# A change to a kernel

A Trainium2 kernel in Tile. Each change is traced through the code before it is run; then its result is given, and at the end why.

## The inputs

From the reference program:

~~~python
D_MODEL = 1024
BATCH = 1
SEQ = 256
DEPTH = 2
N_META = 16
GRID_W = 64
Q_BLOCK = 128
HEAD_DIM = 64
A_HEADS = D_MODEL // 256
A_VDIM = 2 * HEAD_DIM
B_HEADS = D_MODEL // 128
B_KV_HEADS = 2
C_HEADS = D_MODEL // 64
C_KV_HEADS = 2
WINDOW = 128
D_FF = 4 * D_MODEL
REL_BUCKETS = 32
REL_MAX_DIST = 128
REL_HEADS = A_HEADS + C_HEADS
ROPE_THETA = 10000.0
ROPE_AXIS_DIM = HEAD_DIM // 2
EPS = 1e-6
NEG_INF = -1e30
N_EVEN = (DEPTH + 1) // 2
N_ODD = DEPTH // 2
A_Q = A_HEADS * 2 * HEAD_DIM
A_K = A_HEADS * 2 * HEAD_DIM
A_V = A_HEADS * A_VDIM
B_Q = B_HEADS * HEAD_DIM
B_K = B_KV_HEADS * HEAD_DIM
B_V = B_KV_HEADS * HEAD_DIM
EVEN_SPLITS = (A_Q, A_Q + A_K, A_Q + A_K + A_V, A_Q + A_K + A_V + B_Q, A_Q + A_K + A_V + B_Q + B_K)
EVEN_IN = A_Q + A_K + A_V + B_Q + B_K + B_V
EVEN_MIX = A_HEADS * A_VDIM + B_HEADS * HEAD_DIM
C_Q = C_HEADS * HEAD_DIM
C_K = C_KV_HEADS * HEAD_DIM
ODD_SPLITS = (C_Q, C_Q + C_K)
ODD_IN = C_Q + 2 * C_K
ODD_MIX = C_HEADS * HEAD_DIM
def setup_inputs(seed=0):
    out = dict(first_inputs(seed))
    for name, value in second_inputs(seed + 1).items():
        if name != "x":
            out[name + "_2"] = value
    return out
def setup_inputs(seed=0):
    import zlib
    import numpy as np
    out = dict(_drawn_inputs(seed))
    spreads = {}
    factors = {'qk_norm': 2.93,
     'sinks': 8.0,
     'kv_norm_2': 4.58,
     'attn_norm_2': 8.0,
     'router_group_b_2': 6.098,
     'router_expert_b_2': 8.0}
    for name, (base, spread) in spreads.items():
        noise = np.random.default_rng([zlib.crc32(name.encode()), seed]).standard_normal(out[name].shape)
        drawn = base * np.exp(spread * noise) if base else spread * noise
        out[name] = __import__('jax').numpy.asarray(drawn.astype(out[name].dtype))
    for name, factor in factors.items():
        out[name] = (out[name] * factor).astype(out[name].dtype)
    return out
~~~

## The kernel

This version passes the check below. Parts that the changes do not touch are left out, as marked.

~~~python
import math
from contextlib import ExitStack
import concourse.bass as bass
import concourse.tile as tile
from concourse import mybir
from concourse._compat import with_exitstack
F32 = mybir.dt.float32
F32R = mybir.dt.float32r
BF16 = mybir.dt.bfloat16
I32 = mybir.dt.int32
AF = mybir.ActivationFunctionType
ALU = mybir.AluOpType
AX = mybir.AxisListType
P = 128
D = 1024
DC = D // P
NM = 16
S = 256
# ... lines 19 to 24 left out
NG, NE, DE = 4, 4, 512
# ... lines 26 to 29 left out
for _n in GAINS:
    SMALL[_n] = (_c, _c + DC)
    _c += DC
for _n, _w in (("subln", 1), ("qn", 1), ("kn", 1), ("sinks", 32), ("lam", 256),
               ("wr0", DC * 20), ("wr1", DC * 20), ("br0", 20), ("br1", 20)):
# ... lines 35 to 37 left out
GAIN_W = DC * len(GAINS)
CONST = {}
_c = 0
for _n, _w in (("ident", P), ("bones", P), ("cosb", T), ("sinb", T)):
    CONST[_n] = (_c, _c + _w)
    _c += _w
CONST0_W = _c
for _n, _w in (("mlow", P), ("mhigh", P), ("causal", P), ("tri", P), ("iota", S), ("w4", 8),
               ("cosm", S), ("sinm", S)):
    CONST[_n] = (_c, _c + _w)
    _c += _w
CONST1_W = _c
for _n, _w in (("cosr", S), ("sinr", S), ("decay", 4 * 3 * P)):
    CONST[_n] = (_c, _c + _w)
    _c += _w
CONST_W = _c
@with_exitstack
def fused_model_kernel(ctx: ExitStack, tc: tile.TileContext, A, out, upto="end"):
    nc = tc.nc
# ... lines 57 to 63 stand in the diff
    tp = ctx.enter_context(tc.tile_pool(name="tp", bufs=2))
    sp = ctx.enter_context(tc.tile_pool(name="sp", bufs=12))
    ps = ctx.enter_context(tc.tile_pool(name="ps", bufs=1, space=PS))
    BANKS = {"mm": 3, "sc": 2, "tr": 2, "po": 1}
    def psum(tag="mm"):
        return ps.tile([P, 512], F32, name="pst_" + tag, tag=tag, bufs=BANKS[tag])
    h = [hp.tile([P, T], F32, name=f"h{c}") for c in range(DC)]
    small = cp.tile([P, SMALL_W], F32, name="small")
    nc.sync.dma_start(small[:, :GAIN_W], A["small"][:, :GAIN_W])
    for c in range(DC):
        nc.sync.dma_start(h[c], A["xT"][:, c, :])
    cst0 = cp.tile([P, CONST0_W], F32, name="cst0")
    cst = {}
    def sm(n):
        a, b = SMALL[n]
        return small[:, a:b]
    def cs(n):
        a, b = CONST[n]
        if b <= CONST0_W:
            return cst0[:, a:b]
        return cst[1][:, a - CONST0_W:b - CONST0_W] if b <= CONST1_W else cst[2][:, a - CONST1_W:b - CONST1_W]
    ident = cs("ident")
    nc.scalar.preload_act_table_set("natural_log_exp_and_others")
    ones = cp.tile([P, P], F32, name="ones")
    nc.vector.memset(ones, 1.0)
    onesb = cp.tile([P, P], BF16, name="onesb")
    nc.vector.memset(onesb, 1.0)
    silu = {}
    def table(name):
# ... lines 93 to 100 stand in the diff
        return r
    def halves(r):
        hi = spl_p.tile([P, 1024], F32R, name="whi", tag="whi")
        lo = spl_p.tile([P, 1024], F32R, name="wlo", tag="wlo")
# ... lines 105 to 118 stand in the diff
    def dense(st, xh, xl, cols, groups, evac, ahead=None):
        nk = len(xh)
        per = 1024 // (nk * P)
        for g in range(groups):
            if g % per == 0:
                hi, lo = (g == 0 and ahead) or st.next()
                hi = hi.rearrange("p (g k m) -> p g k m", g=per, k=nk)
                lo = lo.rearrange("p (g k m) -> p g k m", g=per, k=nk)
            a, b = cols(g) if callable(cols) else cols
            pt = psum()[:, :b - a]
            for k in range(nk):
                wh, wl = hi[:, g % per, k, :], lo[:, g % per, k, :]
                nc.tensor.matmul(pt, wh, xh[k][:, a:b], start=(k == 0), stop=False)
                nc.tensor.matmul(pt, wh, xl[k][:, a:b], start=False, stop=False)
                nc.tensor.matmul(pt, wl, xh[k][:, a:b], start=False, stop=(k == nk - 1))
            evac(g, pt)
    def dense_tok(st, xh, xl, blocks, evac):
        for b in range(blocks):
            pts = [psum() for _ in range(2)]
            for u in range(4):
                hi, lo = st.next()
                hi = hi.rearrange("p (k n) -> p k n", k=2)
                lo = lo.rearrange("p (k n) -> p k n", k=2)
                for k in range(2):
                    kk = u * 2 + k
                    for t in range(2):
                        a, c = xh[kk][:, t * P:(t + 1) * P], xl[kk][:, t * P:(t + 1) * P]
                        nc.tensor.matmul(pts[t], a, hi[:, k, :], start=(kk == 0), stop=False)
                        nc.tensor.matmul(pts[t], a, lo[:, k, :], start=False, stop=False)
                        nc.tensor.matmul(pts[t], c, hi[:, k, :], start=False, stop=(kk == 7))
            for t in range(2):
                evac(b, t, pts[t])
    def rsqrt(v, y, t):
        nc.scalar.activation(y, v, AF.Ln)
        nc.scalar.activation(y, y, AF.Exp, scale=-0.5)
        nc.vector.tensor_tensor(t, y, y, op=ALU.mult)
        nc.vector.scalar_tensor_tensor(t, t, -0.5, v, op0=ALU.mult, op1=ALU.mult)
        nc.vector.scalar_tensor_tensor(y, t, 1.5, y, op0=ALU.add, op1=ALU.mult)
        return y
    class Squares:
        def __init__(self, n, pool=None, key=""):
            self.n, self.acc, self.fin, self.pool, self.key = n, None, None, pool or rp, key
        def tmp(self, shape=None):
            if shape:
                return sp.tile(shape, F32, name="tn", tag="tn")
            return self.pool.tile([P, T], F32, name="tn", tag="tn" + self.key, bufs=2 if self.key else 3)[:, :self.n]
        def keep(self, name):
            return self.pool.tile([P, T], F32, name=name, tag=name + self.key, bufs=1 if name == "fin" else 2)[:, :self.n]
        def add(self, x, scale=1.0, last=False):
            if self.acc is None:
                self.acc = self.keep("acc")
                nc.scalar.activation(self.acc, x, AF.Square, scale=scale)
                return
            q = self.keep("fin") if last else self.tmp()
            nc.scalar.activation(q, x, AF.Square, scale=scale)
            if last:
                self.fin = q
            else:
                nc.gpsimd.tensor_tensor(self.acc, self.acc, q, op=ALU.add)
        def sums(self, kind, lhs=None, bank="mm"):
            parts = [x for x in (self.acc, self.fin) if x is not None]
            if kind == "rows":
                pt = psum(bank)[:, :self.n]
                for i, x in enumerate(parts):
                    nc.tensor.matmul(pt, ones if lhs is None else lhs, x, start=(i == 0), stop=(i == len(parts) - 1))
                return pt
            pt = psum(bank)[:, :2]
            for t in range(2):
                for i, x in enumerate(parts):
# ... lines 188 to 190 left out
        def scale(self, kind, n, pt):
            if kind == "rows":
                v, y, t = self.tmp(), self.keep("R"), self.tmp()
            else:
                v, y, t = (sp.tile([P, 2], F32, name="tn", tag="tn2") for _ in range(3))
            nc.vector.tensor_scalar(v, pt, 1.0 / n, EPS, op0=ALU.mult, op1=ALU.add)
            return rsqrt(v, y, t)
        def rows(self, n, lhs=None, bank="mm"):
            return self.scale("rows", n, self.sums("rows", lhs, bank))
        def cols(self, n, bank="mm"):
            return self.scale("cols", n, self.sums("cols", None, bank))
    def prep(x, g, c, n):
        hi = xp.tile([P, T], F32R, name="xh", tag="xh")[:, :n]
        lo = xp.tile([P, T], F32R, name="xl", tag="xl")[:, :n]
        gc = sm(g)[:, c:c + 1]
        nc.scalar.activation(hi, x, AF.Copy, scale=gc)
        nc.vector.scalar_tensor_tensor(lo, x, gc, hi.bitcast(F32), op0=ALU.mult, op1=ALU.subtract)
        return hi, lo
    def prep_all(xs, g, n, squares=True):
        sq = Squares(n) if squares else None
        his, los = [], []
        for c in range(DC):
            a, b = prep(xs[c], g, c, n)
            his.append(a)
            los.append(b)
            if squares:
                sq.add(xs[c])
        return his, los, sq
    def dump(tiles, n):
        for c in range(DC):
            nc.sync.dma_start(out[:, c, :], tiles[c][:, T - S:] if n == T else tiles[c])
    def mlp(layer, lo_col, pre, nxt):
        n = T - lo_col
        xs = [h[c][:, lo_col:] for c in range(DC)]
        xh, xl, sq = pre.hi, pre.lo, pre.sq
        su, sd = Stream(A[f"w_up{layer}"]), Stream(A[f"w_down{layer}"])
        state = {}
        with tc.tile_pool(name=f"mlp{layer}", bufs=16) as mp:
            def up(q):
                uh, ul = [], []
                def evac(g, pt):
                    if "R" not in state:
                        state["R"] = sq.rows(D)
                    u = tp.tile([P, T], F32, name="u", tag="u")[:, :n]
                    nc.vector.scalar_tensor_tensor(u, pt, 0.0, state["R"], op0=ALU.max, op1=ALU.mult)
                    nc.scalar.activation(u, u, AF.Square)
                    a = mp.tile([P, T], F32R, name="uh", tag="uh")[:, :n]
                    b = mp.tile([P, T], F32R, name="ul", tag="ul")[:, :n]
                    split_to(a, b, u, nc.gpsimd)
                    uh.append(a)
                    ul.append(b)
                dense(su, xh, xl, (0, n), 8, evac)
                return uh, ul
            def down(q, u):
                def evac(c, pt):
                    nc.vector.tensor_tensor(xs[c], xs[c], pt, op=ALU.add)
                    if q == 3:
                        nxt(c)
                dense(sd, u[0], u[1], (0, n), DC, evac)
            prev = None
            for q in range(4):
                cur = up(q)
                if prev is not None:
                    down(q - 1, prev)
                prev = cur
            down(3, prev)
    class Next:
        def __init__(self, xs, g, n, g2=None):
            self.xs, self.g, self.n = xs, g, n
            self.hi, self.lo, self.sq = [], [], Squares(n)
        def __call__(self, c):
            a, b = prep(self.xs[c], self.g, c, self.n)
            self.hi.append(a)
            self.lo.append(b)
            self.sq.add(self.xs[c], last=c == DC - 1)
    def bc(ap, n):
        return bass.AP(tensor=ap.tensor, offset=ap.offset, ap=[*ap.ap, [0, n]])
    class MoePrep:
        def __init__(self, layer):
            self.l, self.sq = layer, Squares(S)
            self.th, self.tl, self.logits = [], [], None
        def __call__(self, c):
            x = hr[c]
            g = tp.tile([P, S], F32, name="hg", tag="hg")
            nc.vector.tensor_scalar(g, x, sm(f"ffn{self.l}")[:, c:c + 1], None, op0=ALU.mult)
            self.sq.add(x, last=c == DC - 1)
            pt = psum("tr")[:, :S]
            for t in range(2):
                nc.tensor.transpose(pt[:, t * P:(t + 1) * P], g[:, t * P:(t + 1) * P], ident)
            a = xp.tile([P, T], F32R, name="th", tag="xh")[:, :S]
            b = xp.tile([P, T], F32R, name="tl", tag="xl")[:, :S]
            split_to(a, b, pt)
            if c == 0:
                self.logits = [psum("sc")[:, :20] for _ in range(2)]
            wr = sm(f"wr{self.l}").rearrange("p (c n) -> p c n", c=DC)
            for t in range(2):
                nc.tensor.matmul(self.logits[t], g[:, t * P:(t + 1) * P], wr[:, c, :], start=(c == 0), stop=(c == DC - 1))
# ... lines 288 to 293 stand in the diff
            for t in range(2):
                nc.vector.scalar_tensor_tensor(lg[:, t, :], pre.logits[t], Rc[:, t:t + 1], sm(f"br{layer}"),
                                               op0=ALU.mult, op1=ALU.add)
            w4 = cs("w4").rearrange("p (t g) -> p t g", t=2)
            s4 = lambda n: mp.tile([P, 2, 4], F32, name=n)
            s1 = lambda n: mp.tile([P, 2], F32, name=n)
            def first_max(x, mx, sel):
                nc.vector.reduce_max(mx, x, axis=AX.X)
                nc.vector.tensor_tensor(sel, x, bc(mx, 4), op=ALU.is_equal)
                nc.vector.tensor_tensor(sel, sel, w4, op=ALU.mult)
                k = mw.tile([P, 2], F32, name="kmax", tag="kmax")
                nc.vector.reduce_max(k, sel, axis=AX.X)
                nc.vector.tensor_tensor(sel, sel, bc(k, 4), op=ALU.is_equal)
            gsel, gmx, gb = s4("gsel"), s1("gmx"), mp.tile([P, 2, 4], BF16, name="gb")
            first_max(lg[:, :, 0:4], gmx, gsel)
            nc.vector.tensor_copy(gb, gsel)
            cnt = psum("po")[:, :4]
            nc.tensor.matmul(cnt, onesb, gb[:, 0, :], start=True, stop=False)
            nc.tensor.matmul(cnt, onesb, gb[:, 1, :], start=False, stop=True)
            prk = psum("mm")[:, :8]
            nc.tensor.matmul(prk[:, 0:4], trib, gb[:, 0, :], start=True, stop=True)
            nc.tensor.matmul(prk[:, 4:8], onesb, gb[:, 0, :], start=True, stop=False)
            nc.tensor.matmul(prk[:, 4:8], trib, gb[:, 1, :], start=False, stop=True)
            kb, cnti = mp.tile([P, 2], F32, name="kb"), mp.tile([1, 1], I32, name="cnti")
            nc.vector.reduce_max(kb[:, 0:1], cnt, axis=AX.X)
            nc.vector.tensor_copy(cnti, kb[0:1, 0:1])
            big, idx = (mp.tile([P, 4], F32, name=n) for n in ("big", "idx"))
            idxi = mp.tile([1, 4], I32, name="idxi")
            i4 = cs("iota")[:, 0:4]
            nc.vector.scalar_tensor_tensor(big, cnt, kb[:, 0:1], cs("w4")[:, 0:4], op0=ALU.is_equal, op1=ALU.mult)
            nc.vector.reduce_max(kb[:, 1:2], big, axis=AX.X)
            nc.vector.tensor_scalar(idx[:, 0:1], kb[:, 1:2], -1.0, 4.0, op0=ALU.mult, op1=ALU.add)
            nc.vector.scalar_tensor_tensor(idx[:, 1:4], i4[:, 0:3], idx[:, 0:1], i4[:, 0:3], op0=ALU.is_ge, op1=ALU.add)
            nc.vector.tensor_copy(idxi, idx[0:1, :])
            pm = mp.tile([P, 4, 4], F32, name="pm")
            i44 = bass.AP(tensor=i4.tensor, offset=i4.offset, ap=[i4.ap[0], [0, 4], [1, 4]])
            nc.vector.tensor_tensor(pm, bc(idx, 4), i44, op=ALU.is_equal)
            gp, rk, rank = s4("gp"), s1("rk"), s4("rank")
            pk = mp.tile([P, 2, 4, 4], F32, name="pk")
            for t in range(2):
                g = gsel[:, t, :]
                nc.vector.tensor_tensor(pk[:, t], pm, bass.AP(tensor=g.tensor, offset=g.offset, ap=[g.ap[0], [0, 4], [1, 4]]),
                                        op=ALU.mult)
# ... lines 337 to 346 stand in the diff
                nc.scalar.activation(ex, ex, AF.Exp)
                nc.vector.reduce_sum(gs, ex, axis=AX.X)
                nc.vector.reciprocal(gs, gs)
                pe = mp.tile([P, 2, 4, 4], F32, name="pe")
                for t in range(2):
                    nc.vector.tensor_tensor(pe[:, t], lg[:, t, 4:20].rearrange("p (g e) -> p g e", g=4),
                                            bc(gsel[:, t, :], 4), op=ALU.mult)
                el = s4("el")
                nc.vector.reduce_sum(el, pe.rearrange("p t g e -> p t e g"), axis=AX.X)
                v1, v2, a1, a2 = s1("v1"), s1("v2"), s4("a1"), s4("a2")
# ... lines 357 to 362 stand in the diff
                nc.vector.tensor_scalar(de, dd, 1.0, None, op0=ALU.add)
                nc.vector.reciprocal(de, de)
                nc.vector.tensor_tensor(de, de, gs, op=ALU.mult)
                nc.vector.tensor_tensor(dd, dd, de, op=ALU.mult)
                cmb = mp.tile([P, 2, 6], F32, name="cmb")
                nc.gpsimd.memset(cmb, 0.0)
                nc.vector.tensor_tensor(a1, a1, bc(de, 4), op=ALU.mult)
                nc.vector.tensor_tensor(a2, a2, bc(dd, 4), op=ALU.mult)
                nc.vector.tensor_tensor(cmb[:, :, 0:4], a1, a2, op=ALU.add)
                nc.vector.tensor_copy(cmb[:, :, 4], Rc)
# ... lines 373 to 450 stand in the diff
                        nc.tensor.transpose(pt[:, i * P:(i + 1) * P], hh[:, i * P:(i + 1) * P], ident)
                    a = mw.tile([P, 4 * P], F32R, name="hTh", tag="hTh")
# ... lines 453 to 519 stand in the diff
            table("natural_log_exp_and_others")
    hr = [h[c][:, NM:] for c in range(DC)]
    st0 = Stream(A["w_in_even"])
    ahead = st0.next()
    x0h, x0l = [], []
    for c in range(DC):
        a, b = prep(h[c], "norm_attn0", c, T)
        x0h.append(a)
        x0l.append(b)
    sq0 = Squares(T)
    for c in range(DC):
        sq0.add(h[c], last=c == DC - 1)
    l0 = ctx.enter_context(ExitStack())
    lp, lw = l0.enter_context(tc.tile_pool(name="l0", bufs=1)), l0.enter_context(tc.tile_pool(name="l0w", bufs=2))
    tabl = lp.tile([32, 20 + NB], F32, name="tabl")
    nc.scalar.dma_start(tabl, A["tabl"])
    nc.scalar.dma_start(cst0, A["consts"][:, :CONST0_W])
    nc.scalar.dma_start(small[:, GAIN_W:], A["small"][:, GAIN_W:])
    tbias_d = nc.dram_tensor("tbias_d", (20, NB), F32, kind="Internal").ap()
    skew = {}
    def bias_rows():
        for a, b in ((0, 512), (512, NB)):
            pt = psum("tr")[:20, :b - a]
# ... lines 543 to 554 left out
    R0 = sq0.rows(D)
    lam = sp.tile([P, 1], F32, name="lam", tag="lam", bufs=1)
    lt = sp.tile([P, 2, 64], F32, name="lt", tag="lt", bufs=1)
    ls = sp.tile([P, 2], F32, name="ls", tag="ls", bufs=1)
# ... lines 559 to 564 left out
    nlam = sp.tile([P, 1], F32, name="nlam", tag="nlam", bufs=1)
    nc.vector.tensor_scalar(nlam, lam, LAM_INIT, -1.0, op0=ALU.add, op1=ALU.mult)
    gsub = sp.tile([P, 1], F32, name="gsub", tag="gsub", bufs=1)
    nc.vector.tensor_scalar(gsub, sm("subln"), 1.0 - LAM_INIT, None, op0=ALU.mult)
    nsink = sp.tile([P, 32], F32, name="nsink", tag="nsink", bufs=1)
# ... lines 570 to 572 left out
    with l0:
# ... lines 574 to 579 left out
        kb = lp.tile([P, T], F32, name="kb")
        mix = [(xp.tile([P, T], F32R, name="xh", tag="xh"), xp.tile([P, T], F32R, name="xl", tag="xl"))
               for i in range(DC)]
        def qk_norm_rope(dst, src, gain, post):
            sq = Squares(T, lw, "b")
            sq.add(src)
            r = sq.rows(64, cs("bones"), "tr")
            n = lw.tile([P, T], F32, name="qn", tag="w", bufs=4)
            nc.vector.scalar_tensor_tensor(n, src, sm(gain), r, op0=ALU.mult, op1=ALU.mult)
            sh = lw.tile([P, T], F32, name="qsh", tag="w", bufs=4)
            nc.vector.stream_shuffle(sh, n, [(i + 16) % 32 for i in range(32)])
            nc.vector.scalar_tensor_tensor(n, n, post, cs("cosb"), op0=ALU.mult, op1=ALU.mult)
            nc.vector.scalar_tensor_tensor(sh, sh, post, cs("sinb"), op0=ALU.mult, op1=ALU.mult)
            nc.vector.tensor_tensor(dst, n, sh, op=ALU.add)
        def turn(src, dst, dstm, c0, n):
            pt = psum("tr")
            for i, (k0, kn) in enumerate(kch):
                nc.tensor.transpose(pt[:kn, i * P:i * P + n], src[:n, k0:k0 + kn], ident[:n, :n])
            nc.scalar.activation(dst[:, :, c0:c0 + n], pt[:, :S].rearrange("p (i n) -> p i n", i=2)[:, :, :n], AF.Copy)
            nc.vector.tensor_copy(dstm[:, c0:c0 + n], pt[:NM, S:S + n])
        def weigh(po, rows, v0, wT, wTm):
            n = rows.stop - rows.start
            for i in range(2):
                nc.tensor.matmul(po[rows, :], va[:, i, v0:v0 + n], wT[:, i, :], start=(i == 0), stop=False)
            nc.tensor.matmul(po[rows, :], vam[:, v0:v0 + n], wTm, start=False, stop=True)
        def evac_a(i):
            def evac(g, pt):
# ... lines 607 to 615 left out
                else:
                    v = lw.tile([P, T], F32, name="vT", tag="vT")
                    nc.vector.tensor_tensor(v, pt, R0, op=ALU.mult)
                    turn(v, va, vam, hd * P, P)
            return evac
        def evac_b(g, pt):
            q = lw.tile([P, T], F32, name="qraw", tag="vT")
            nc.vector.tensor_tensor(q, pt, R0, op=ALU.mult)
            if g == 0:
                qk_norm_rope(kb, q, "kn", 1.0)
            elif g == 1:
                turn(q, va, vam, 4 * P, P)
            else:
                qk_norm_rope(qb[g - 2], q, "qn", 0.125)
        def attn_a(hd):
            aT = lw.tile([P, 2, T], F32, name="aT", tag="aT")
            aTm = lw.tile([NM, T], F32, name="aTm", tag="aTm")
            for q0, qn, toff in qt:
                e = lw.tile([P, 2, T], F32, name="eA", tag="eA", bufs=3)
                mx = sp.tile([P, 2], F32, name="mx", tag="mx")
                sm_ = sp.tile([P, 2], F32, name="sm", tag="sm")
                for c in range(2):
                    pt = psum("sc")[:qn, :T]
# ... lines 639 to 641 left out
                    nc.vector.tensor_tensor_reduce(e[:qn, c, :], pt, b, -1.0, -NEG, op0=ALU.add, op1=ALU.min,
                                                   accum_out=mx[:qn, c:c + 1])
                for c in range(2):
                    nc.scalar.activation(e[:qn, c, :], e[:qn, c, :], AF.Exp, scale=-1.0, bias=mx[:qn, c:c + 1],
# ... lines 646 to 648 left out
                nc.scalar.activation(e[:qn, 0, :], e[:qn, 0, :], AF.Copy, scale=sm_[:qn, 0:1])
                nc.vector.scalar_tensor_tensor(e[:qn, 0, :], e[:qn, 1, :], sm_[:qn, 1:2], e[:qn, 0, :],
                                               op0=ALU.mult, op1=ALU.add)
                turn(e[:, 0, :], aT, aTm, q0, qn)
            po = psum("po")[:, :T]
            weigh(po, slice(0, P), hd * P, aT, aTm)
            o = lw.tile([P, T], F32, name="oA", tag="o")
            nc.scalar.activation(o, po, AF.Copy)
            sq = Squares(T, lw, "a")
            sq.add(o)
            r = sq.rows(P, None, "po")
            nc.vector.scalar_tensor_tensor(o, o, gsub, r, op0=ALU.mult, op1=ALU.mult)
            split_to(mix[hd][0], mix[hd][1], o)
        def attn_b(j):
            po = psum("po")[:, :T]
            for kv in range(2):
                sl = slice(kv * 64, (kv + 1) * 64)
                bT = lw.tile([P, 2, T], F32, name="bT", tag="aT")
                bTm = lw.tile([NM, T], F32, name="bTm", tag="aTm")
                for q0, qn, _ in qt:
                    pt = psum("sc")[:qn, :T]
                    nc.tensor.matmul(pt, qb[j][sl, q0:q0 + qn], kb[sl, :], start=True, stop=True)
                    e = lw.tile([P, T], F32, name="eB", tag="eB", bufs=4)
                    mx = sp.tile([P, 2], F32, name="mx", tag="mx")
                    nc.vector.reduce_max(mx[:qn, 0:1], pt, axis=AX.X, negate=True)
# ... lines 674 to 676 left out
                    turn(e, bT, bTm, q0, qn)
                weigh(po, sl, 4 * P + kv * 64, bT, bTm)
            o = lw.tile([P, T], F32, name="oB", tag="o")
            nc.scalar.activation(o, po, AF.Copy)
            split_to(mix[4 + j][0], mix[4 + j][1], o)
        for i in range(2):
            dense(st0, x0h, x0l, (0, T), 6, evac_a(i), None if i else ahead)
# ... lines 684 to 710 left out
    trib = cp.tile([P, P], BF16, name="trib")
# ... lines 712 to 716 left out
    hr = [h[c][:, NM:] for c in range(DC)]
    with tc.tile_pool(name="l1", bufs=1) as lp, tc.tile_pool(name="l1w", bufs=2) as lw:
# ... lines 719 to 742 left out
        def attn_c(j):
            e = lw.tile([P, 4, T], F32, name="eC", tag="eC", bufs=3)
            st = sp.tile([P, 3, 4], F32, name="stC", tag="stC")
# ... lines 746 to 769 left out
            for kv in range(2):
                pr = psum("tr")
# ... lines 772 to 784 left out
            po = psum("po")[:, :S]
# ... lines 786 to 793 left out
        st = Stream(A["w_in_odd"])
# ... lines 795 to 816 left out
    class NextRet:
        def __init__(self):
            self.hi, self.lo, self.s1, self.s2 = [], [], Squares(S), Squares(S)
        def __call__(self, c):
            hi = xp.tile([P, T], F32R, name="xh", tag="xh")[:, :S]
            lo = xp.tile([P, T], F32R, name="xl", tag="xl")[:, :S]
# ... lines 823 to 835 left out
        pt = sq2.sums(kind)
        v = sp.tile([P, 2], F32, name="tn", tag="tn2") if n == 2 else sq2.tmp()
        nc.vector.tensor_tensor(v, pt, r1, op=ALU.mult)
# ... lines 839 to 842 left out
    with tc.tile_pool(name="ret", bufs=1) as lp, tc.tile_pool(name="retw", bufs=2) as lw:
# ... lines 844 to 846 left out
        _, rc = both(nr.s1, nr.s2, "cols")
# ... lines 848 to 853 left out
        st = Stream(A["ret"])
        def proj(hd):
            qk = [lw.tile([P, S], F32, name=f"qk{i}", tag=f"qk{i}") for i in range(4)]
            vt = lw.tile([P, 2, 512], F32, name="vret", tag="vret")
            sg = [lw.tile([P, S], F32, name=f"sg{i}", tag=f"sg{i}") for i in range(4)]
# ... lines 859 to 880 left out
        def retain(hd, qk, vt, sg):
# ... lines 882 to 891 left out
            for ec in range(4):
                po = psum("tr")[:, :S]
# ... lines 894 to 902 left out
            for ec in range(4):
# ... lines 904 to 907 left out
                lo = xp.tile([P, T], F32R, name="xl", tag="xl")[:, :S]
# ... lines 909 to 918 left out
        pr, ys = proj(0), []
        for hd in range(4):
            ys += retain(hd, *pr)
            if hd < 3:
                pr = proj(hd + 1)
# ... lines 924 to 929 left out
    class NextKv:
        def __init__(self):
            self.kv, self.q, self.sq = ([], []), ([], []), Squares(S)
# ... lines 933 to 943 left out
    with tc.tile_pool(name="mb", bufs=1) as lp, tc.tile_pool(name="mbw", bufs=2) as lw:
# ... lines 945 to 964 left out
        def attn_m(hd):
# ... lines 966 to 971 left out
            st = sp.tile([P, 4], F32, name="stM", tag="stM")
# ... lines 973 to 983 left out
            po = psum("po")[:, :S]
# ... lines 985 to 990 left out
            lo = xp.tile([P, T], F32R, name="xl", tag="xl")[:, :S]
# ... lines 992 to 1004 left out
        st = Stream(A["w_q"])
# ... lines 1006 to 1009 left out
        st = Stream(A["w_o"])
# ... lines 1011 to 1015 left out
    class Last:
        def __init__(self):
            self.sq = Squares(S)
# ... lines 1019 to 1026 left out
        o = tp.tile([P, S], F32, name="of", tag="of", bufs=2)
        nc.vector.scalar_tensor_tensor(o, hr[c], sm("final2")[:, c:c + 1], R, op0=ALU.mult, op1=ALU.mult)
        nc.sync.dma_start(out[:, c, :], o)
def _units(w):
# ... lines 1031 to 1033 left out
    per = 2048 // k * 8 // 8 if k <= 2048 else 1
    per = max(1, 2048 // k)
# ... lines 1036 to 1050 left out
def _constants():
# ... lines 1052 to 1083 left out
    c["iota"] = np.tile(np.arange(S, dtype=f), (P, 1))
# ... lines 1085 to 1093 left out
def _layout(i):
# ... lines 1095 to 1112 left out
    hot = (np.arange(32)[:, None] == _bucket()[None, :]).astype(np.float32)
# ... lines 1114 to 1159 left out
~~~

## The check

Each version is built for the chip and then run in the instruction-level simulator with its race detector on. The run must end, and the outputs must be finite and agree with the reference within bounds. A version can fail by a data race, a semaphore race, a deadlock, NaN or inf, wrong values, a read of memory that it has not written, or a refusal by the build. The simulator fills memory that was never written with NaN and refuses most reads of bytes that still belong to an earlier tile. Tile gives a tile its slot at its first write; tiles of one tag take their slots in the order in which the code first writes them, while other ready work may be reordered; a deadlock over slots is found when the kernel is built.

## Change 1, to the kernel above

~~~diff
--- before.py
+++ after.py
@@ -57,7 +57,7 @@
     PS = bass.MemoryType.PSUM
     cp = ctx.enter_context(tc.tile_pool(name="cp", bufs=1))
     hp = ctx.enter_context(tc.tile_pool(name="hp", bufs=1))
-    raw_p = ctx.enter_context(tc.tile_pool(name="raw", bufs=4))
+    raw_p = ctx.enter_context(tc.tile_pool(name="raw", bufs=1))
     spl_p = ctx.enter_context(tc.tile_pool(name="spl", bufs=4))
     xp = ctx.enter_context(tc.tile_pool(name="xp", bufs=16))
     rp = ctx.enter_context(tc.tile_pool(name="rp", bufs=2))
@@ -93,8 +93,11 @@
         with tc.issue_after(silu["last"]) if silu else ExitStack():
             nc.scalar.preload_act_table_set(name)
     RAW = 2048
+    ring = [raw_p.tile([P, RAW], F32, name=f"raw{i}") for i in range(4)]
+    turns = [0]
     def load(ap, i, first):
-        r = raw_p.tile([P, RAW], F32, name="raw", tag="raw")
+        r = ring[turns[0] % len(ring)]
+        turns[0] += 1
         src = ap[i] if isinstance(i, int) else ap[bass.ds(i, 1)].rearrange("o p n -> (o p) n")
         for c in ((slice(0, 1024), slice(1024, RAW)) if first else (slice(0, RAW),)):
             nc.sync.dma_start(r[:, c], src[:, c])
@@ -105,14 +108,21 @@
         split_to(hi, lo, r)
         return hi, lo
     class Stream:
-        def __init__(self, ap, at=None):
-            self.ap, self.i, self.at = ap, 0, at
+        def __init__(self, ap, at=0, have=()):
+            self.ap, self.i, self.at, self.have, self.split = ap, 0, at, list(have), []
+        def fetch(self, n):
+            for j in range(n):
+                self.have.append(load(self.ap, self.at + j, j == 0))
         def next(self, i=None):
             i, per = self.i if i is None else i, RAW // 1024
             self.i = i + 1
-            if i % per == 0:
-                self.raw = load(self.ap, i // per if self.at is None else self.at + i // per, i == 0)
-            return halves(self.raw[:, i % per * 1024:(i % per + 1) * 1024])
+            if i < len(self.split):
+                return self.split[i]
+            j = i // per
+            if i % per == 0 and j >= len(self.have):
+                self.raw = load(self.ap, self.at + j, i == 0)
+            raw = self.have[j] if j < len(self.have) else self.raw
+            return halves(raw[:, i % per * 1024:(i % per + 1) * 1024])
     def split_to(hi, lo, src, eng=None):
         nc.scalar.activation(hi, src, AF.Copy)
         (eng or nc.vector).tensor_tensor(lo, src, hi.bitcast(F32), op=ALU.subtract)
@@ -288,6 +298,8 @@
             self.th.append(a)
             self.tl.append(b)
     def moe(layer, pre, nxt):
+        head = Stream(A[f"w_exp{layer}"])
+        head.fetch(4)
         Rc = pre.sq.cols(D, "po")
         with tc.tile_pool(name=f"moe{layer}", bufs=1) as mp, tc.tile_pool(name=f"moew{layer}", bufs=2) as mw:
             lg = mp.tile([P, 2, 20], F32, name="lg")
@@ -337,10 +349,11 @@
             nc.vector.reduce_sum(gp, pk, axis=AX.X)
             nc.vector.tensor_tensor(rank, prk.rearrange("p (t g) -> p t g", t=2), gsel, op=ALU.mult)
             nc.vector.reduce_sum(rk, rank, axis=AX.X)
-            G = [mp.tile([P, 5 * P], F32R, name=f"G{t}") for t in range(2)]
-            cg = mp.tile([P, 5, 8], F32, name="cg")
-            cr = mp.tile([P, 5, 4], F32, name="cr")
+            G = [mp.tile([P, 7 * P], F32R, name=f"G{t}") for t in range(2)]
+            cg = mp.tile([P, 7, 8], F32, name="cg")
+            cr = mp.tile([P, 7, 4], F32, name="cr")
             ch, cl = (mp.tile([P, 2, 6], F32R, name=n) for n in ("cmbh", "cmbl"))
+            chosen = s4("chosen")
             def weights():
                 ex, gs = s4("ex"), s1("gs")
                 nc.vector.tensor_tensor(ex, lg[:, :, 0:4], bc(gmx, 4), op=ALU.subtract)
@@ -357,6 +370,7 @@
                 first_max(el, v1, a1)
                 nc.vector.scalar_tensor_tensor(el, a1, NEG, el, op0=ALU.mult, op1=ALU.add)
                 first_max(el, v2, a2)
+                nc.vector.tensor_tensor(chosen, a1, a2, op=ALU.add)
                 dd, de = s1("dd"), s1("de")
                 nc.vector.tensor_tensor(dd, v2, v1, op=ALU.subtract)
                 nc.scalar.activation(dd, dd, AF.Exp)
@@ -373,78 +387,57 @@
                 split_to(ch, cl, cmb)
             weights()
             PU = 24 * 2048 // RAW
-            def experts(big):
-                sel = gp if big else gsel
-                TILES = [(0, 1), (2,), (3,), (4,)] if big else [(p,) for p in range(NG)]
-                nt = 5 if big else 4
-                X, Y, ahead, streams = {}, {}, [], {}
-                def hot(p):
-                    c = slice(TILES[p][0] * P, (TILES[p][-1] + 1) * P)
-                    for t in range(2):
-                        nc.vector.tensor_scalar(G[t][:, c], cs("iota")[:, :c.stop - c.start], rk[:, t:t + 1],
-                                                sel[:, t, p:p + 1], op0=ALU.is_equal, op1=ALU.mult)
-                def gather(a, b, k):
+            def run(units):
+                X, Y, streams = {}, {}, {}
+                def gather(u):
+                    n = min(2, len(units) - u)
+                    for i in range(u, u + n):
+                        sel, slot = units[i][2:]
+                        for t in range(2):
+                            nc.vector.tensor_scalar(G[t][:, i * P:(i + 1) * P], cs("iota")[:, :P], slot[:, t:t + 1],
+                                                    sel[:, t:t + 1], op0=ALU.is_equal, op1=ALU.mult)
+                    a, b = u + n - 2, u + n
                     for c in range(DC):
                         for w, src in enumerate((pre.th, pre.tl)):
-                            pt = psum()[:, :(b - a) * P]
+                            pt = psum()[:, :2 * P]
                             for t in range(2):
                                 nc.tensor.matmul(pt, src[c][:, t * P:(t + 1) * P], G[t][:, a * P:b * P],
                                                  start=(t == 0), stop=(t == 1))
-                            x = mp.tile([P, 2 * P], F32R, name=f"X{k}{w}{c}", tag=f"X{k}{w}{c}")
+                            k = "AB"[u // 2 % 2]
+                            x = mp.tile([P, 2 * P], F32R, name=f"X{k}{w}{c}", tag=f"X{k}{w}{c}")[:, :n * P]
                             if w == 0:
-                                nc.scalar.activation(x[:, :(b - a) * P], pt, AF.Copy)
+                                nc.scalar.activation(x, pt[:, (2 - n) * P:], AF.Copy)
                             else:
-                                nc.vector.tensor_copy(x[:, :(b - a) * P], pt)
-                            for tl in range(a, b):
-                                X[tl, w, c] = x[:, (tl - a) * P:(tl - a + 1) * P]
-                def combine():
-                    for p in range(1 if big else 2, NG):
-                        hot(p)
-                    pc = psum("po")
-                    for i in range(nt):
+                                nc.vector.tensor_copy(x, pt[:, (2 - n) * P:])
+                            for i in range(n):
+                                X[u + i, w, c] = x[:, i * P:(i + 1) * P]
+                    pc = psum("po")[:, :n * 8]
+                    for i in range(n):
                         for j, (t, w) in enumerate(((0, ch), (0, cl), (1, ch), (1, cl))):
-                            nc.tensor.matmul(pc[:, i * 8:i * 8 + 6], G[t][:, i * P:(i + 1) * P], w[:, t, :],
+                            nc.tensor.matmul(pc[:, i * 8:i * 8 + 6], G[t][:, (u + i) * P:(u + i + 1) * P], w[:, t, :],
                                              start=(j == 0), stop=(j == 3))
-                    nc.vector.tensor_copy(cg[:, :nt, 0:6], pc[:, :nt * 8].rearrange("p (g n) -> p g n", g=nt)[:, :, 0:6])
-                    for i in range(nt):
+                    nc.vector.tensor_copy(cg[:, u:u + n, 0:6], pc.rearrange("p (g n) -> p g n", g=n)[:, :, 0:6])
+                    for i in range(u, u + n):
                         nc.vector.tensor_scalar(cr[:, i, :], cg[:, i, 0:4], cg[:, i, 4:5], None, op0=ALU.mult)
-                GATHERS = {0: (0, 2, "B"), 1: (2, 4, "S"), 3: (4, 5, "S")} if big else {0: (0, 2, "B"), 2: (2, 4, "S")}
-                def up(p, e):
-                    if e == 0:
-                        at = nc.sync.value_load(idxi[0:1, p:p + 1], min_val=0, max_val=NG - 1) if big else p
-                        streams[p] = Stream(A[f"w_exp{layer}"], at * PU)
-                        if p == 0:
-                            hot(0)
-                            if not big:
-                                hot(1)
-                            ahead.append(streams[0].next())
-                        if p in GATHERS:
-                            gather(*GATHERS[p])
-                        if p == 0:
-                            combine()
-                    sgs = []
+                def up(u, e):
+                    sg = mw.tile([P, DE], F32, name="sg", tag="sg")
                     for w in range(2):
-                        pts = [psum() for _ in TILES[p]]
-                        for u in range(4):
-                            hi, lo = ahead.pop() if ahead else streams[p].next(12 * e + 4 * w + u)
+                        pt = psum()
+                        for j in range(4):
+                            hi, lo = units[u][0].next(12 * e + 4 * w + j)
                             hi = hi.rearrange("p (k n) -> p k n", k=2)
                             lo = lo.rearrange("p (k n) -> p k n", k=2)
                             for k in range(2):
-                                kk = 2 * u + k
-                                for pt, tl in zip(pts, TILES[p]):
-                                    xa, xb = X[tl, 0, kk], X[tl, 1, kk]
-                                    nc.tensor.matmul(pt, xa, hi[:, k, :], start=(kk == 0), stop=False)
-                                    nc.tensor.matmul(pt, xa, lo[:, k, :], start=False, stop=False)
-                                    nc.tensor.matmul(pt, xb, hi[:, k, :], start=False, stop=(kk == 7))
-                        for i, (pt, tl) in enumerate(zip(pts, TILES[p])):
-                            if w == 0:
-                                sg = mw.tile([P, DE], F32, name="sg", tag="sg")
-                                nc.scalar.activation(sg, pt, AF.Silu, scale=cg[:, tl, 4:5])
-                                sgs.append(sg)
-                            else:
-                                nc.vector.scalar_tensor_tensor(sgs[i], pt, cr[:, tl, e:e + 1], sgs[i],
-                                                               op0=ALU.mult, op1=ALU.mult)
-                    return sgs
+                                kk = 2 * j + k
+                                xa, xb = X[u, 0, kk], X[u, 1, kk]
+                                nc.tensor.matmul(pt, xa, hi[:, k, :], start=(kk == 0), stop=False)
+                                nc.tensor.matmul(pt, xa, lo[:, k, :], start=False, stop=False)
+                                nc.tensor.matmul(pt, xb, hi[:, k, :], start=False, stop=(kk == 7))
+                        if w == 0:
+                            nc.scalar.activation(sg, pt, AF.Silu, scale=cg[:, u, 4:5])
+                        else:
+                            nc.vector.scalar_tensor_tensor(sg, pt, cr[:, u, e:e + 1], sg, op0=ALU.mult, op1=ALU.mult)
+                    return sg
                 def turn(hh):
                     pt = psum("po")
                     for i in range(4):
@@ -453,67 +446,83 @@
                     b = mw.tile([P, 4 * P], F32R, name="hTl", tag="hTl")
                     split_to(a, b, pt)
                     return a, b
-                def bank(p, i):
-                    return ("sc", "tr")[i if big else p % 2]
-                def down(p, e, hT):
-                    wide = len(TILES[p]) == 2
-                    opens, closes = (e != 3, e != 2) if wide else (e == 0, e == NE - 1)
-                    if opens:
-                        Y[p] = [[psum(bank(p, i)) for _ in range(2)] for i in range(len(TILES[p]))]
+                def down(u, e, hT):
+                    es = units[u][1]
+                    if e == es[0]:
+                        Y[u] = [psum(("sc", "tr")[u % 2]) for _ in range(2)]
                     for kk in range(4):
-                        hi, lo = streams[p].next(12 * e + 8 + kk)
-                        for i in range(len(TILES[p])):
-                            xa, xb = (x[:, kk * P:(kk + 1) * P] for x in hT[i])
-                            for n in range(2):
-                                c = slice(n * 512, (n + 1) * 512)
-                                first, fin = opens and kk == 0, closes and kk == 3
-                                nc.tensor.matmul(Y[p][i][n], xa, hi[:, c], start=first, stop=False)
-                                nc.tensor.matmul(Y[p][i][n], xa, lo[:, c], start=False, stop=False)
-                                nc.tensor.matmul(Y[p][i][n], xb, hi[:, c], start=False, stop=fin)
-                    if wide and closes:
-                        for i in range(2):
-                            for n in range(2):
-                                c = slice(n * 512, (n + 1) * 512)
-                                if e == 0:
-                                    nc.scalar.activation(ysum[:, i, c], Y[p][i][n], AF.Copy)
-                                else:
-                                    nc.vector.tensor_tensor(ysum[:, i, c], ysum[:, i, c], Y[p][i][n], op=ALU.add)
-                    if e == NE - 1:
-                        scatter(p, wide)
-                def scatter(p, wide):
-                    for i, tl in enumerate(TILES[p]):
-                        gt = mw.tile([P, S], F32R, name="GT", tag="GT")
-                        pt = psum("po")[:, :S]
-                        for t in range(2):
-                            nc.tensor.transpose(pt[:, t * P:(t + 1) * P], G[t][:, tl * P:(tl + 1) * P].bitcast(F32), ident)
-                        nc.scalar.activation(gt, pt, AF.Copy)
-                        yh = mw.tile([P, D], F32R, name="yh", tag="yh", bufs=1)
-                        yl = mw.tile([P, D], F32R, name="yl", tag="yl", bufs=1)
+                        hi, lo = units[u][0].next(12 * e + 8 + kk)
+                        xa, xb = (x[:, kk * P:(kk + 1) * P] for x in hT)
                         for n in range(2):
                             c = slice(n * 512, (n + 1) * 512)
-                            split_to(yh[:, c], yl[:, c], ysum[:, i, c] if wide else Y[p][i][n])
-                        for c in range(DC):
-                            pt = psum("tr" if big else bank(p + 1, 0))[:, :S]
-                            nc.tensor.matmul(pt, yh[:, c * P:(c + 1) * P], gt, start=True, stop=False)
-                            nc.tensor.matmul(pt, yl[:, c * P:(c + 1) * P], gt, start=False, stop=True)
-                            nc.vector.tensor_tensor(hr[c], hr[c], pt, op=ALU.add)
-                one = [[(p, e) for e in range(NE)] for p in range(NG)]
-                jobs = sum(one, [])
-                if big:
-                    ysum = mp.tile([P, 2, D], F32, name="ysum")
-                    jobs = one[0][:1] + one[1] + one[0][1:2] + one[2] + one[0][2:] + one[3]
+                            first, fin = e == es[0] and kk == 0, e == es[-1] and kk == 3
+                            nc.tensor.matmul(Y[u][n], xa, hi[:, c], start=first, stop=False)
+                            nc.tensor.matmul(Y[u][n], xa, lo[:, c], start=False, stop=False)
+                            nc.tensor.matmul(Y[u][n], xb, hi[:, c], start=False, stop=fin)
+                    if e == es[-1]:
+                        scatter(u)
+                def scatter(u):
+                    gt = mw.tile([P, S], F32R, name="GT", tag="GT")
+                    pt = psum("po")[:, :S]
+                    for t in range(2):
+                        nc.tensor.transpose(pt[:, t * P:(t + 1) * P], G[t][:, u * P:(u + 1) * P].bitcast(F32), ident)
+                    nc.scalar.activation(gt, pt, AF.Copy)
+                    yh = mw.tile([P, D], F32R, name="yh", tag="yh", bufs=1)
+                    yl = mw.tile([P, D], F32R, name="yl", tag="yl", bufs=1)
+                    for n in range(2):
+                        c = slice(n * 512, (n + 1) * 512)
+                        split_to(yh[:, c], yl[:, c], Y[u][n])
+                    for c in range(DC):
+                        pt = psum(("tr", "sc")[u % 2])[:, :S]
+                        nc.tensor.matmul(pt, yh[:, c * P:(c + 1) * P], gt, start=True, stop=False)
+                        nc.tensor.matmul(pt, yl[:, c * P:(c + 1) * P], gt, start=False, stop=True)
+                        nc.vector.tensor_tensor(hr[c], hr[c], pt, op=ALU.add)
+                gather(0)
                 todo = None
-                for p, e in jobs:
-                    hh = up(p, e)
-                    if todo:
-                        down(*todo)
-                    todo = (p, e, [turn(x) for x in hh])
+                for u in range(len(units)):
+                    for e in units[u][1]:
+                        hh = up(u, e)
+                        if u % 2 == 0 and e == units[u][1][-1] and u + 2 < len(units):
+                            gather(u + 2)
+                        if todo:
+                            down(*todo)
+                        todo = (u, e, turn(hh))
                 down(*todo)
-            most = nc.values_load(cnti[0:1, 0:1], min_val=0, max_val=S)
+            W, ALL = A[f"w_exp{layer}"], list(range(NE))
+            place = lambda p: nc.sync.value_load(idxi[0:1, p:p + 1], min_val=0, max_val=NG - 1) * PU
+            most, first = (nc.values_load(x, min_val=0, max_val=b) for x, b in ((cnti, S), (idxi[0:1, 0:1], NG - 1)))
+            at = turns[0]
+            def group0():
+                turns[0] = at
+                return Stream(W, 0, head.have)
             with tc.If(most > P) as cmp:
-                experts(True)
+                mine, slots, more = s4("mine"), s4("slots"), mp.tile([1, 1], I32, name="more")
+                mb = mp.tile([P, 2, 4], BF16, name="mb")
+                nc.vector.tensor_tensor(mine, chosen, bc(gp[:, :, 0], 4), op=ALU.mult)
+                nc.vector.tensor_copy(mb, mine)
+                pr = psum("po")[:, :12]
+                nc.tensor.matmul(pr[:, 0:4], trib, mb[:, 0, :], start=True, stop=True)
+                nc.tensor.matmul(pr[:, 4:8], onesb, mb[:, 0, :], start=True, stop=False)
+                nc.tensor.matmul(pr[:, 4:8], trib, mb[:, 1, :], start=False, stop=True)
+                nc.tensor.matmul(pr[:, 8:12], onesb, mb[:, 0, :], start=True, stop=False)
+                nc.tensor.matmul(pr[:, 8:12], onesb, mb[:, 1, :], start=False, stop=True)
+                nc.vector.tensor_copy(slots, pr[:, 0:8].rearrange("p (t e) -> p t e", t=2))
+                nc.vector.reduce_max(kb[:, 0:1], pr[:, 8:12], axis=AX.X)
+                nc.vector.tensor_copy(more, kb[0:1, 0:1])
+                def each(st):
+                    return [(st, [e], mine[:, :, e], slots[:, :, e]) for e in range(NE)]
+                def whole(st, p):
+                    return [(st, ALL, gp[:, :, p], rk)]
+                with tc.If(first < 1) as cmp0:
+                    run(each(group0()) + sum((whole(Stream(W, p * PU), p) for p in range(1, NG)), []))
+                with cmp0.Else():
+                    run(whole(group0(), 1) + sum((whole(Stream(W, place(p)), p) for p in range(2, NG)), [])
+                        + each(Stream(W, place(0))))
+                with tc.If(nc.values_load(more, min_val=0, max_val=S) > P):
+                    nc.vector.tensor_scalar(slots, slots, -float(P), None, op0=ALU.add)
+                    run(each(Stream(W, place(0))))
             with cmp.Else():
-                experts(False)
+                run([(Stream(W, g * PU) if g else group0(), ALL, gsel[:, :, g], rk) for g in range(NG)])
             silu.clear()
             for c in range(DC):
                 nxt(c)
~~~

### Trace

1. Hunks in order.
 - `raw_p` goes to bufs=1. Four tiles `raw0`..`raw3` form `ring`, and `turns[0] % 4` picks the next one to load. The tag "raw" disappears.
 - `Stream` has `at=0`, `have`, `split` (always empty) and `fetch`.
 - `moe` starts with `head.fetch(4)`.
 - `G` grows to 7*P columns, `cg` and `cr` to 7 rows; `chosen` is new.
 - `weights` adds `chosen = a1 + a2`.
 - `experts` becomes `run(units)`: tags `XA..`/`XB..`, PSUM tags mm, po, sc, tr. `ysum` and the doubled tile path go.
 - The branches: `most > P`, inside it `first < 1`/Else and `more > P`, with new tiles `mine`, `slots`, `mb`, `more`.

2. Ring identity. Do four tiles in a bufs=1 pool share one slot? Each has its own name, as `h{c}` has in `hp` at bufs=1, where eight live tiles already depend on it. There are four slots of 2048*4 = 8192 B, the same 32 KiB as before.

3. Ring reuse in an ordinary stream. With per = 2, `next` at even i loads a raw tile and splits its first half; odd i splits the second half. Load m+4 overwrites load m. Each rewrite is a WAR on one tile, and Tile derives its waits from access history. Could a later trace line still need load m? The old tag had four slots and every tile's accessors had to finish before the fifth load got a slot from it, so no more than four loads were held at once. In the printed calls `dense` takes 8 or 6 halves and `dense_tok` 4 per block, even counts, so `su` and `sd` alternate at whole raws.

4. Head prefetch. Say turns = t on entry; `fetch(4)` writes slots t..t+3 mod 4 with blocks 0..3 of group 0, and `at` = t+4. No other `load` is printed between. `group0` resets `turns[0] = at`, so each Python-traced branch that calls it begins from the same slot.
 - First trip: `up(0,0)` asks i = 0..7, so j = 0..3, all from `have`.
 - Then `up` for e=1 (i = 12..19 of this stream in a whole unit, or the next unit of `each`) loads j = 6 into slot t, i.e. over block 0, already split.
 - Then `down(0,0)` asks i = 8..11, loads j = 4 and 5, each consumed at once as i, i+1.
 Does any earlier unit load before the head is used? In `each(group0())` and `whole(group0(), 1)` the head stream is unit 0, and building the other Streams loads nothing. Closed.

5. Which group is 0 in the big branch? `idx[0] = 4 - max(big)`, and `idx[1:4] = i + (i >= idx[0])`. If idx[0] = 0 then positions 1..3 are groups 1..3, matching `Stream(W, p * PU)`. If idx[0] = 2, positions 1..3 are 0, 1, 3: position 1 is group 0, matching `whole(group0(), 1)`, and 2, 3 use `place(p)`. For the last case idx[0] = 3 gives 0, 1, 2. Every offset is at most 3*24 + 23 = 95.

6. Expert selection. `chosen` is written after `first_max(el, v2, a2)` and before a1 and a2 are scaled, so both are still one-hot; `weights()` runs before any branch. `mine` multiplies by `gp[:, :, 0]` with a zero-step last dim, shape [P,2,4]. `pr[:, 0:4]` = trib on block 0, `pr[:, 4:8]` = ones on block 0 plus trib on block 1, `pr[:, 8:12]` totals. This is the layout that gives `prk`, so `slots` follows the ranks' convention. Does starting a second group in the bank harm the first? The Trainium skill's PSUM page says a first matmul clears bits, not data, over the bank; each group here is closed before the next opens, and the open one is the only one accumulating. Twelve columns fit in one 512-column bank.

7. Capacity. For an expert with 150 tokens: the first pass matches slots 0..127; `more` = 150 > 128, so `slots - 128` gives 0..21 for the rest and negative values for the first 128, which match no iota. An expert's two passes cover each token once. Other groups have at most 256 - 129 = 127 tokens, one tile. In the small branch each group has at most 128. `rk` is per token and masked by `sel`.

8. `gather` by hand for seven units.
 - u=0: n=2, a=0, b=2, tags A, units 0 and 1.
 - u=2: called after `up(0, last)`, tags B.
 - u=4: called after `up(2, last)`, tags A again; last reader was `up(1, last)`, traced earlier.
 - u=6: called after `up(4, last)`, n=1, a=5, b=7. G column block 5 was written by `gather(4)` and block 6 now, so both operands are written. `pt[:, P:]` is unit 6; x is its first P columns. Tag B's last reader `up(3, last)` is past.
 For `pc`, the index is `u + i`, not a, so block 6 goes to cg row 6. Columns 6 and 7 of each eight are not read. With four units n is always 2.

9. PSUM slots. `Y[u]` takes both slots of sc for even u, tr for odd u; `scatter(u)` uses the other tag. Could that other tag be held by Y[u+1] or Y[u-1]? The trace order is down(u, last) with its scatter, then down(u+1, first); Y[u-1] was split in its own scatter. For single-expert units `es[0] == es[-1]`, so the group opens at kk=0, closes at kk=3 and scatters in the same call. po: `pc`, `turn`, `scatter` and `pr` each evacuate before the next allocation. mm: `up` holds one, `gather` one at a time; `prk` was read in `rank`. No cycle appears.

10. mw slots. `sg` lives from silu to `turn(hh)` in the same trip; `hTh`/`hTl` live to the next `down`, two slots. The sequence up, gather, down(previous), turn needs two hT at most in trace order: the new one is written after the old is read. `yh`, `yl` at bufs=1 are reread and released within `scatter`.

11. Branch values. `most`, `first` are loaded before the If; `more` inside, after its copy; `place` on sync, the engine that issues the raw DMAs. `first < 1` is an ordinary register comparison, and `cmp0.Else()` directly follows its If. `cnti` unsliced is a [1,1] int32 tile. Is a stale `kb` read possible? kb[:,0:1]'s earlier readers, `cnti` and `big`, precede on the vector queue, and the conflict is on one tile that Tile tracks.

12. Space. G adds 2*256*4 = 2048 B, the small tiles a few hundred; `ysum` removes 2*1024*4 = 8192 B. X stays at 32 tiles of 1024 B. This shrinks.

13. Engines. The added ops are vector work on SBUF or one PSUM input, and bf16 matmuls; GpSimd touches no PSUM. `trib` and `onesb` are bf16 and written before. In the branches `hr[c]` is only accumulated, while gathers read `pre.th`/`pre.tl`, so a second pass sees unchanged inputs.

14. Weighing. No traced access lacks a writer, a slot or a right index. The riskiest access is the prefetched head read inside three branches while later loads reuse its slots; `turns[0] = at` together with unit 0 consuming i = 0..7 first closes it. Residual doubt lies in the nested branches with register loads inside and in the omitted lines. The forecast is that the version passes.

Verdict before the run: it passes the check (chance of passing: 82 in 100).

### Result

The version passed the check.

## Why change 1 passed

A near version deadlocked:

~~~text
DeadlockException: Deadlock detected!
Tile raw_10544 (needed by I-10545, InstDMACopy from kernel.py::100) is waiting for a slot of tag 'raw' (without tag= or offset=, a tile's tag is its name) of pool 'raw' (bufs=4); all of that tag's slots are held by raw_10087, raw_10090, raw_10092, raw_10094.
If the tiles on a line above must be live at the same time, raise bufs= for their tag or give some of them another tag.
  line 1159, in kernel: build(nc, a)
  line 1151, in build: with tile.TileContext(nc) as tc:
~~~

From that version to this one:

~~~diff
--- before.py
+++ after.py
@@ -58,5 +58,5 @@
     cp = ctx.enter_context(tc.tile_pool(name="cp", bufs=1))
     hp = ctx.enter_context(tc.tile_pool(name="hp", bufs=1))
-    raw_p = ctx.enter_context(tc.tile_pool(name="raw", bufs=4))
+    raw_p = ctx.enter_context(tc.tile_pool(name="raw", bufs=1))
     spl_p = ctx.enter_context(tc.tile_pool(name="spl", bufs=4))
     xp = ctx.enter_context(tc.tile_pool(name="xp", bufs=16))
@@ -94,6 +94,9 @@
             nc.scalar.preload_act_table_set(name)
     RAW = 2048
+    ring = [raw_p.tile([P, RAW], F32, name=f"raw{i}") for i in range(4)]
+    turns = [0]
     def load(ap, i, first):
-        r = raw_p.tile([P, RAW], F32, name="raw", tag="raw")
+        r = ring[turns[0] % len(ring)]
+        turns[0] += 1
         src = ap[i] if isinstance(i, int) else ap[bass.ds(i, 1)].rearrange("o p n -> (o p) n")
         for c in ((slice(0, 1024), slice(1024, RAW)) if first else (slice(0, RAW),)):
@@ -489,5 +492,8 @@
             place = lambda p: nc.sync.value_load(idxi[0:1, p:p + 1], min_val=0, max_val=NG - 1) * PU
             most, first = (nc.values_load(x, min_val=0, max_val=b) for x, b in ((cnti, S), (idxi[0:1, 0:1], NG - 1)))
-            group0 = lambda: Stream(W, 0, head.have)
+            at = turns[0]
+            def group0():
+                turns[0] = at
+                return Stream(W, 0, head.have)
             with tc.If(most > P) as cmp:
                 mine, slots, more = s4("mine"), s4("slots"), mp.tile([1, 1], I32, name="more")
~~~

The risky place is `head.fetch(4)`: group 0's first four blocks are loaded before the `If` and read in three alternative branches through `head.have`. In the near version each `load` took a new tile of tag "raw" with four slots. Its message shows raw_10544 waiting while raw_10087, raw_10090, raw_10092 and raw_10094 hold them. These four are likely the prefetch: the id gap of 3 then 2 and 2 fits a first load with two DMAs.

The rule, from the message and Tile's release after all accessors, is that a slot frees only when every reader is done. Later branches also read those tiles, so a fifth load inside the first branch waits for readers traced after it.

`r = ring[turns[0] % len(ring)]` removes the slot request. Four tiles with separate names keep their memory, and a rewrite is an ordinary ordered write after the split that read it. Block 6 is the first new load; it lands on block 0's tile after `up(0, 0)` has split blocks 0 to 3.

`turns[0] = at` states the restart explicitly. By count a `run` that starts from the head adds 20 + 72 = 92 loads and the extra one 24, all multiples of 4, so the slot would agree here without it (not run).

On a chip. No chip run of this version is shown, and a pass in the simulator leaves that open.

The trace in hindsight. The forecast was right. Steps 2 to 4 decided it: named ring tiles, ordered rewrites, and blocks 0 to 3 split before block 6 overwrites the first. The main gap is that no step asked whether the old tag could have released a head tile that later branches still read. Step 3 states the rule, "every tile's accessors had to finish before the fifth load got a slot from it", without applying it to the branches. Step 14 credits `turns[0] = at`, though 92 and 24 loads leave the slot unchanged modulo 4. Step 3 on other streams, step 5 on `w4` and step 7 on the ranks rested partly on left-out lines. The pass settles the nested-branch doubt only for the build and for the branches that this run took in the simulator.

To carry over. When tiles loaded before an `If` are read in several branches, check whether a further load inside the first branch needs a slot of the same tag: the release waits for readers in all branches. With a fixed ring of named tiles, check instead that each rewrite follows the last read in that branch.
